# A change to a kernel

A Trainium2 kernel in Tile. Each change is traced through the code before it is run; then its result is given, and at the end why.

## The inputs

From the reference program:

~~~python
D_MODEL = 2048
BATCH = 1
SEQ = 512
DEPTH = 1
EPS = 1e-6
BLOCK = 128
NEG_INF = -1e30
MLA_HEADS = 8
MLA_NOPE = 128
MLA_ROPE = 64
MLA_V = 128
MLA_Q_RANK = 512
MLA_KV_RANK = 256
MLA_QK = MLA_NOPE + MLA_ROPE
ROPE_THETA = 10000.0
SWA_HEADS = 16
SWA_KV_HEADS = 2
SWA_HD = 64
SWA_GROUP = SWA_HEADS // SWA_KV_HEADS
WINDOW = 128
N_BUCKETS = 32
MAX_DISTANCE = 128
PEER_HEADS = 8
PEER_NKEYS = 128
PEER_N = PEER_NKEYS * PEER_NKEYS
PEER_DQ = 256
PEER_TOPK = 16
PEER_CHUNK = 64
MLA_OUT = MLA_HEADS * MLA_V
SWA_OUT = SWA_HEADS * SWA_HD
MIX_WIDTH = MLA_OUT + SWA_OUT
IN_SPLITS = (MLA_Q_RANK, MLA_KV_RANK, MLA_ROPE, SWA_HEADS * SWA_HD, SWA_KV_HEADS * SWA_HD, SWA_KV_HEADS * SWA_HD)
IN_COLS = sum(IN_SPLITS)
kernel_name = "hybrid_mla_swa_peer_block"
_drawn_inputs = setup_inputs
def setup_inputs(seed: int = 0) -> dict:
    key = jax.random.key(seed)
    ks = jax.random.split(key, 24)
    f32 = jnp.float32
    L = DEPTH
    def nrm(k, shape, scale):
        return jax.random.normal(k, shape, f32) * scale
    def gain(k, shape):
        return 1.0 + 0.05 * jax.random.normal(k, shape, f32)
    x = jax.random.normal(ks[0], (BATCH, SEQ, D_MODEL), f32)
    offset = jax.random.randint(ks[1], (BATCH, 1), 0, 1024, dtype=jnp.int32)
    positions = (offset + jnp.arange(SEQ, dtype=jnp.int32)[None, :]).astype(jnp.int32)
    return {
        "x": x,
        "positions": positions,
        "norm1_gain": gain(ks[2], (L, D_MODEL)),
        "w_in": nrm(ks[3], (L, D_MODEL, IN_COLS), D_MODEL ** -0.5),
        "q_a_gain": gain(ks[4], (L, MLA_Q_RANK)),
        "w_q_b": nrm(ks[5], (L, MLA_Q_RANK, MLA_HEADS * MLA_QK), MLA_Q_RANK ** -0.5),
        "kv_a_gain": gain(ks[6], (L, MLA_KV_RANK)),
        "w_kv_b": nrm(ks[7], (L, MLA_KV_RANK, MLA_HEADS * (MLA_NOPE + MLA_V)), MLA_KV_RANK ** -0.5),
        "mla_q_gain": gain(ks[8], (L, MLA_QK)),
        "mla_k_gain": gain(ks[9], (L, MLA_QK)),
        "swa_q_gain": gain(ks[10], (L, SWA_HD)),
        "swa_k_gain": gain(ks[11], (L, SWA_HD)),
        "swa_sinks": nrm(ks[12], (L, SWA_HEADS), 1.0),
        "rel_bias_table": nrm(ks[13], (N_BUCKETS, SWA_HEADS), 0.5),
        "group_out_gain": gain(ks[14], (L, MIX_WIDTH)),
        "w_out": nrm(ks[15], (L, MIX_WIDTH, D_MODEL), MIX_WIDTH ** -0.5),
        "norm2_gain": gain(ks[16], (L, D_MODEL)),
        "peer_w_q": nrm(ks[17], (L, D_MODEL, PEER_HEADS * PEER_DQ), D_MODEL ** -0.5),
        "peer_sub_keys": nrm(ks[18], (L, PEER_HEADS, 2, PEER_NKEYS, PEER_DQ // 2), (PEER_DQ // 2) ** -0.5),
        "peer_u": nrm(ks[19], (L, PEER_N, D_MODEL), D_MODEL ** -0.5),
        "peer_v": nrm(ks[20], (L, PEER_N, D_MODEL), 0.3),
    }
def setup_inputs(seed=0):
    import zlib
    import numpy as np
    out = dict(_drawn_inputs(seed))
    spreads = {}
    factors = {'swa_sinks': 3.629}
    for name, (base, spread) in spreads.items():
        noise = np.random.default_rng([zlib.crc32(name.encode()), seed]).standard_normal(out[name].shape)
        drawn = base * np.exp(spread * noise) if base else spread * noise
        out[name] = __import__('jax').numpy.asarray(drawn.astype(out[name].dtype))
    for name, factor in factors.items():
        out[name] = (out[name] * factor).astype(out[name].dtype)
    return out
~~~

## The kernel

This version passes the check below.

~~~python
import math
from contextlib import ExitStack
import numpy as np
import concourse.bass as bass
import concourse.tile as tile
from concourse import mybir
from concourse._compat import with_exitstack
F32 = mybir.dt.float32
F32R = mybir.dt.float32r
BF16 = mybir.dt.bfloat16
I32 = mybir.dt.int32
U32 = mybir.dt.uint32
AF = mybir.ActivationFunctionType
ALU = mybir.AluOpType
AX = mybir.AxisListType
PSUM = bass.MemoryType.PSUM
DRAM = bass.MemoryType.DRAM
D = 2048
S = 512
NT = S // 128
KC = D // 128
EPS = 1e-6
NEG = -1e30
HA, NOPE, ROPE, VD = 8, 128, 64, 128
QR, KVR = 512, 256
QK = NOPE + ROPE
HS, HD = 16, 64
NB, MAXD = 32, 128
PH, NK, TOPK = 8, 128, 16
SLOTS = PH * TOPK
TG = 128
TD = S - TG
SG = 8
NSG = NK // SG
GT = 16
WLO = 2
NEGBIG = -3.0e38
TWO_PI = 2.0 * math.pi
def bucket_starts():
    ex = NB // 2
    n = np.arange(1, MAXD + 1)
    large = ex + (np.log(n / ex) / math.log(MAXD / ex) * (NB - ex)).astype(np.int64)
    b = np.where(n < ex, n, np.minimum(large, NB - 1))
    return [int(n[b >= k].min()) for k in range(1, NB)]
@with_exitstack
def block_kernel(ctx, tc, x, positions, norm1_gain, w_in, q_a_gain, w_q_b, kv_a_gain, w_kv_b, mla_q_gain,
                 mla_k_gain, swa_q_gain, swa_k_gain, swa_sinks, rel_bias_table, group_out_gain, w_out,
                 norm2_gain, peer_w_q, peer_sub_keys, peer_u, peer_v, out, dbg=None):
    nc = tc.nc
    dbg = dbg or {}
    x, out = x[0], out[0]
    w_in, w_q_b, w_kv_b, w_out, w_pq = w_in[0], w_q_b[0], w_kv_b[0], w_out[0], peer_w_q[0]
    u_rows, v_rows = peer_u[0], peer_v[0]
    def rows(ap, off, n, parts=128):
        return bass.AP(tensor=ap.tensor, offset=ap.offset + off, ap=[[0, parts], [1, n]])
    def column(ap, off, n):
        return bass.AP(tensor=ap.tensor, offset=ap.offset + off, ap=[[1, n], [1, 1]])
    def pool(name, bufs=1, side=None, stack=ctx, **kw):
        return stack.enter_context(tc.tile_pool(name=name, bufs=bufs, side=side, reuse_waits="tile", **kw))
    consts = pool("consts")
    small = pool("small", bufs=6)
    psum = pool("psum", space=PSUM)
    dram = pool("dram", space=DRAM)
    wpool = pool("wpool", side="right")
    def acc_tile(name="acc"):
        return psum.tile([128, 512], F32, name=name, tag="acc", bufs=5)
    def tp_tile(name="tp"):
        return psum.tile([128, 512], F32, name=name, tag="tp", bufs=3)
    def probe(name, ap):
        if name in dbg:
            nc.sync.dma_start(dbg[name], ap)
    ident = consts.tile([128, 128], F32, name="ident")
    nc.gpsimd.memset(ident, 1.0)
    nc.gpsimd.affine_select(ident, ident, pattern=[[1, 128]], compare_op=ALU.is_equal, fill=0.0, base=0,
                            channel_multiplier=-1)
    identb = consts.tile([128, 128], BF16, name="identb")
    nc.vector.tensor_copy(identb, ident)
    causal = consts.tile([128, 128], BF16, name="causal")
    nc.gpsimd.memset(causal, 0.0)
    nc.gpsimd.affine_select(causal, causal, pattern=[[-1, 128]], compare_op=ALU.is_ge, fill=NEG, base=0,
                            channel_multiplier=1)
    band = consts.tile([128, 2, 2, 128], BF16, name="band")
    nc.gpsimd.memset(band, 0.0)
    for r in range(2):
        nc.gpsimd.affine_select(band[:, r, 0, :], band[:, r, 0, :], pattern=[[1, 128]],
                                compare_op=ALU.is_gt, fill=NEG, base=0, channel_multiplier=-1)
        nc.gpsimd.affine_select(band[:, r, 1, :], band[:, r, 1, :], pattern=[[-1, 128]],
                                compare_op=ALU.is_ge, fill=NEG, base=0, channel_multiplier=1)
    mhalf = consts.tile([128, 16], F32, name="mhalf")
    nc.gpsimd.memset(mhalf, -0.5)
    def gain_column(ap, off, n, name):
        t = consts.tile([128, 1], F32, name=name)
        for r in range(128 // n):
            nc.sync.dma_start(t[r * n:(r + 1) * n], column(ap, off, n))
        return t
    def gain_rows(p, ap, off, n, name):
        t = p.tile([128, n], F32, name=name)
        nc.sync.dma_start(t, rows(ap, off, n))
        return t
    def rsq(ss, n, width, post=1.0):
        r = small.tile([128, n], F32, name="rs", tag=f"rs{n}")
        nc.gpsimd.tensor_scalar(r, ss, 1.0 / (width * post * post), EPS / (post * post), op0=ALU.mult, op1=ALU.add)
        nc.gpsimd.tensor_tensor(r, r, mhalf[:, :n], op=ALU.pow)
        return r
    def split(hi, lo, src):
        nc.scalar.activation(hi, src, AF.Copy)
        return nc.vector.tensor_tensor(lo, src, hi.bitcast(F32), op=ALU.subtract)
    class Filler:
        def __init__(self):
            self.queue, self.credit = [], 0.0
        def add(self, gen):
            self.queue.append(gen)
        def run(self, budget):
            self.credit = min(self.credit + budget, 4.0)
            while self.queue and self.credit > 0:
                cost = next(self.queue[0], None)
                if cost is None:
                    self.queue.pop(0)
                else:
                    self.credit -= cost
        def drain(self):
            for g in self.queue:
                for _ in g:
                    pass
            self.queue = []
    filler = Filler()
    later = []
    def flush(n=None):
        for _ in range(len(later) if n is None else min(n, len(later))):
            later.pop(0)()
    def weights(src, k0, kn, c0, n):
        raw = wpool.tile([128, 2, 512], F32, name="wraw", bufs=4)
        hi = wpool.tile([128, 2, 512], F32R, name="whi", bufs=3)
        lo = wpool.tile([128, 2, 512], F32R, name="wlo", bufs=WLO)
        with tc.high_priority(offset=1500):
            nc.sync.dma_start(raw[:, :kn, :n],
                              src[k0 * 128:(k0 + kn) * 128, c0:c0 + n].rearrange("(k p) n -> p k n", p=128))
            split(hi[:, :kn, :n], lo[:, :kn, :n], raw[:, :kn, :n])
        return hi, lo
    def products(o, lhs, t, k0, kc, w, n):
        for k in range(2):
            kk = k0 + k
            nc.tensor.matmul(o, lhs(0, kk, t), w[0][:, k, :n], start=kk == 0, stop=False)
            nc.tensor.matmul(o, lhs(0, kk, t), w[1][:, k, :n], start=False, stop=False)
            nc.tensor.matmul(o, lhs(1, kk, t), w[0][:, k, :n], start=False, stop=kk == kc - 1)
    def gemm(lhs, kc, src, c0, n, evac, nt=NT, budget=0.0):
        acc = [acc_tile() for _ in range(nt)]
        for k0 in range(0, kc, 2):
            w = weights(src, k0, 2, c0, n)
            for t in range(nt):
                products(acc[t][:, :n], lhs, t, k0, kc, w, n)
                if k0 == kc - 2:
                    evac(t, acc[t])
            if k0 < kc - 2:
                flush(1)
            filler.run(budget)
    def blocks(pair):
        return lambda hl, kk, t: pair[hl][:, kk, t * 128:(t + 1) * 128]
    def transpose_split(src, n, th, tl, t):
        for c0 in range(0, n, 4):
            m = min(4, n - c0)
            tp = tp_tile()
            for c in range(m):
                nc.tensor.transpose(tp[:, c * 128:(c + 1) * 128], src[:, (c0 + c) * 128:(c0 + c + 1) * 128], ident)
            split(th[:, c0:c0 + m, t * 128:(t + 1) * 128], tl[:, c0:c0 + m, t * 128:(t + 1) * 128],
                  tp[:, :m * 128].rearrange("p (c q) -> p c q", c=m))
    lat_stack = ExitStack()
    lat = pool("lat", side="right", stack=lat_stack)
    qlT = [lat.tile([128, QR // 128, S], F32R, name=f"qlT{i}") for i in range(2)]
    kvT = [lat.tile([128, KVR // 128, S], F32R, name=f"kvT{i}") for i in range(2)]
    kpe = lat.tile([128, NT, ROPE], F32, name="kpe")
    sspe = lat.tile([128, NT], F32, name="sspe")
    qsT = [lat.tile([128, 4, S], F32, name=f"qsT{c}") for c in range(2)]
    ksT = lat.tile([128, 2, S], F32, name="ksT")
    vsw = lat.tile([128, NT, 2 * HD], F32, name="vsw")
    cost = lat.tile([128, NT, 32], F32, name="cost")
    sint = lat.tile([128, NT, 32], F32, name="sint")
    st1 = ExitStack()
    p1 = pool("p1", stack=st1)
    xT = [p1.tile([128, KC, S], F32R, name=f"xT{i}") for i in range(2)]
    st0 = ExitStack()
    p0 = pool("p0", bufs=2, stack=st0)
    for t in range(NT):
        xt = p0.tile([128, D], F32, name="xt")
        nc.sync.dma_start(xt, x[t * 128:(t + 1) * 128, :])
        if t == 0:
            g1 = p0.tile([128, D], F32, name="g1", bufs=1)
            nc.sync.dma_start(g1, rows(norm1_gain, 0, D))
        sqx = p0.tile([128, D], BF16, name="sqx", bufs=1)
        ss = small.tile([128, 1], F32, name="ss")
        nc.scalar.activation(sqx, xt, AF.Square, accum_out=ss)
        rs = rsq(ss, 1, D)
        nc.vector.scalar_tensor_tensor(xt, xt, rs, g1, op0=ALU.mult, op1=ALU.mult)
        transpose_split(xt, KC, xT[0], xT[1], t)
    st0.close()
    p1w = pool("p1w", bufs=2, stack=st1)
    qag = gain_rows(p1, q_a_gain, 0, QR, "qag")
    kvag = gain_rows(p1, kv_a_gain, 0, KVR, "kvag")
    kgr = gain_rows(lat, mla_k_gain, NOPE, ROPE, "kgr")
    qgr = gain_rows(lat, mla_q_gain, NOPE, ROPE, "qgr")
    sq_gain = gain_column(swa_q_gain, 0, HD, "sq_gain")
    sk_gain = gain_column(swa_k_gain, 0, HD, "sk_gain")
    mq_gain = gain_column(mla_q_gain, 0, NOPE, "mq_gain")
    mk_gain = gain_column(mla_k_gain, 0, NOPE, "mk_gain")
    sinks = gain_rows(consts, swa_sinks, 0, HS, "sinks")
    posi = p1.tile([128, NT], I32, name="posi")
    nc.sync.dma_start(posi, bass.AP(tensor=positions.tensor, offset=positions.offset, ap=[[1, 128], [128, NT]]))
    posf = p1.tile([128, NT], F32, name="posf")
    nc.vector.tensor_copy(posf, posi)
    invf = p1.tile([128, 32], F32, name="invf")
    half = ROPE // 2
    for i in range(half):
        nc.vector.memset(invf[:, i:i + 1], float(np.float32(10000.0) ** np.float32(-i / half)))
    def tables():
        ang = p1.tile([128, NT, 32], F32, name="ang")
        nc.vector.tensor_tensor(ang, posf[:, :, None].to_broadcast([128, NT, 32]),
                                invf[:, None, :].to_broadcast([128, NT, 32]), op=ALU.mult)
        kr = p1.tile([128, NT, 32], F32, name="kr")
        magic = 12582912.0
        nc.vector.tensor_scalar(kr, ang, 1.0 / TWO_PI, magic, op0=ALU.mult, op1=ALU.add)
        nc.vector.tensor_scalar(kr, kr, -magic, None, op0=ALU.add)
        c1 = 6.28125
        c2 = float(np.float32(round((TWO_PI - c1) * 2 ** 20) / 2 ** 20))
        c3 = float(np.float32(TWO_PI - c1 - c2))
        for c in (c1, c2, c3):
            nc.vector.scalar_tensor_tensor(ang, kr, -c, ang, op0=ALU.mult, op1=ALU.add)
        nc.vector.tensor_scalar(ang, ang, -math.pi, math.pi, op0=ALU.max, op1=ALU.min)
        nc.scalar.activation(sint, ang, AF.Sin)
        nc.scalar.activation(kr, ang, AF.Sin, scale=0.5)
        nc.vector.tensor_tensor(kr, kr, kr, op=ALU.mult)
        nc.vector.tensor_scalar(cost, kr, -2.0, 1.0, op0=ALU.mult, op1=ALU.add)
        yield 3.0
    filler.add(tables())
    def rope(eng, p, dst, src, cos, sin, shape):
        a = [p.tile(shape, F32, name=f"rope{i}", tag=f"rope{i}") for i in range(2)]
        nd = len(shape)
        def part(ap, i):
            return ap[:, :, :, i * 32:(i + 1) * 32] if nd == 4 else ap[:, :, i * 32:(i + 1) * 32]
        for i, op in ((0, ALU.subtract), (1, ALU.add)):
            eng.tensor_tensor(a[0], part(src, i), cos, op=ALU.mult)
            eng.tensor_tensor(a[1], part(src, 1 - i), sin, op=ALU.mult)
            eng.tensor_tensor(part(dst, i), a[0], a[1], op=op)
    def ev_q(t, ps):
        n = p1w.tile([128, QR], F32, name="latn", bufs=4)
        sq = p1w.tile([128, QR], F32, name="sq", tag="sq")
        ss = small.tile([128, 1], F32, name="ss")
        nc.scalar.activation(n, ps, AF.Copy)
        nc.scalar.activation(sq, n, AF.Square, accum_out=ss)
        rs = rsq(ss, 1, QR)
        nc.vector.scalar_tensor_tensor(n, n, rs, qag, op0=ALU.mult, op1=ALU.mult)
        later.append(lambda: transpose_split(n, QR // 128, qlT[0], qlT[1], t))
    kraw = p1.tile([128, NT, ROPE], F32, name="kraw")
    def ev_kv(t, ps):
        n = p1w.tile([128, QR], F32, name="latn", bufs=4)
        sq = p1w.tile([128, QR], F32, name="sq", tag="sq")
        ss = small.tile([128, 1], F32, name="ss")
        w = KVR + ROPE
        nc.scalar.activation(n[:, :w], ps[:, :w], AF.Copy)
        nc.scalar.activation(sq[:, :KVR], n[:, :KVR], AF.Square, accum_out=ss)
        nc.scalar.activation(sq[:, KVR:w], n[:, KVR:w], AF.Square, accum_out=sspe[:, t:t + 1])
        rs = rsq(ss, 1, KVR)
        nc.vector.tensor_tensor(kraw[:, t, :], n[:, KVR:w], kgr, op=ALU.mult)
        nc.vector.scalar_tensor_tensor(n[:, :KVR], n[:, :KVR], rs, kvag, op0=ALU.mult, op1=ALU.mult)
        later.append(lambda: transpose_split(n, KVR // 128, kvT[0], kvT[1], t))
    def head_rs(p, ps, nh, width, post=1.0):
        sq = p.tile([128, nh, width], F32, name="sq", tag="sq")
        nc.scalar.activation(sq, ps, AF.Square)
        ss = small.tile([128, nh], F32, name="hss", tag=f"hss{nh}")
        nc.vector.tensor_reduce(ss, sq, axis=AX.X, op=ALU.add)
        return rsq(ss, nh, width, post)
    def ev_ks(t, ps):
        n = p1w.tile([128, QR], F32, name="latn", bufs=4)
        nc.scalar.activation(n[:, :2 * HD], ps[:, :2 * HD], AF.Copy)
        nc.scalar.activation(vsw[:, t, :], ps[:, 2 * HD:4 * HD], AF.Copy)
        k3 = n[:, :2 * HD].rearrange("p (g d) -> p g d", g=2)
        rs = head_rs(p1w, k3, 2, HD)
        kn = n[:, 256:].rearrange("p (g r d) -> p g r d", g=2, r=2)
        for r in range(2):
            nc.vector.tensor_tensor(kn[:, :, r, :], k3, rs[:, :, None].to_broadcast([128, 2, HD]), op=ALU.mult)
        def rest():
            tp = tp_tile()
            for g in range(2):
                nc.tensor.transpose(tp[:, g * 128:(g + 1) * 128], n[:, 256 + g * 128:384 + g * 128], ident)
            nc.scalar.activation(ksT[:, :, t * 128:(t + 1) * 128], tp[:, :256].rearrange("p (g q) -> p g q", g=2),
                                 AF.Copy, scale=sk_gain)
        later.append(rest)
    def ev_qs(c):
        def f(t, ps):
            qn = p1w.tile([128, QR], F32, name="latn", bufs=4)
            nc.scalar.activation(qn, ps, AF.Copy)
            q3 = qn.rearrange("p (h d) -> p h d", h=8)
            rs = head_rs(p1w, q3, 8, HD, HD ** -0.5)
            nc.vector.tensor_tensor(q3, q3, rs[:, :, None].to_broadcast([128, 8, HD]), op=ALU.mult)
            def rest():
                tp = tp_tile()
                for j in range(4):
                    nc.tensor.transpose(tp[:, j * 128:(j + 1) * 128], qn[:, j * 128:(j + 1) * 128], ident)
                nc.scalar.activation(qsT[c][:, :, t * 128:(t + 1) * 128], tp.rearrange("p (j q) -> p j q", j=4),
                                     AF.Copy, scale=sq_gain)
            later.append(rest)
        return f
    PITCH = 128 * 128
    bias_d = dram.tile([1, 64 + NT * HS * PITCH], F32, name="bias_d")
    def bias():
        pb = p1
        starts = [-1e9] + bucket_starts()
        lor = pb.tile([128, 4, NB], F32, name="lor")
        for b in range(NB):
            nc.gpsimd.memset(lor[:, :, b:b + 1], float(starts[b]))
        tp = tp_tile()
        nc.tensor.transpose(tp[:, :128], lor.rearrange("p n b -> p (n b)"), ident)
        loc = pb.tile([128, 1], F32, name="loc")
        nc.scalar.activation(loc, tp[:, :1], AF.Copy)
        ppi = pb.tile([128, 256], I32, name="ppi")
        nc.gpsimd.memset(ppi[:32, :128], 0)
        for n in range(NT):
            lo = 128 if n == 0 else 0
            nc.sync.dma_start(ppi[n * 32:(n + 1) * 32, lo:], rows(positions, n * 128 - 128 + lo, 256 - lo, 32))
        pp = pb.tile([128, 256], F32, name="pp")
        nc.vector.tensor_copy(pp, ppi)
        thr = pb.tile([128, 128], F32, name="thr")
        nc.vector.tensor_scalar(thr, pp[:, 128:], loc, None, op0=ALU.subtract)
        tcur = pb.tile([128, NT * HS], F32, name="tcur")
        tprev = pb.tile([128, NT * HS], F32, name="tprev")
        nc.gpsimd.memset(tcur, 0.0)
        nc.gpsimd.memset(tprev, 0.0)
        for n in range(NT):
            nc.sync.dma_start(tcur[n * 32:(n + 1) * 32, n * HS:(n + 1) * HS], rel_bias_table)
            nc.sync.dma_start(tprev[n * 32 + 1:(n + 1) * 32, n * HS:(n + 1) * HS], rel_bias_table[:NB - 1, :])
        nc.vector.tensor_tensor(tcur, tcur, tprev, op=ALU.subtract)
        tpart = [pb.tile([128, NT * HS], BF16, name=f"tpart{i}") for i in range(3)]
        for i in range(3):
            nc.vector.tensor_copy(tpart[i], tcur)
            if i < 2:
                nc.vector.tensor_tensor(tcur, tcur, tpart[i], op=ALU.subtract)
        zpad = pb.tile([1, 64], F32, name="zpad")
        nc.gpsimd.memset(zpad, 0.0)
        nc.sync.dma_start(bias_d[:, :64], zpad)
        yield 2.0
        for q0 in range(0, 128, 8):
            ge = p1w.tile([128, 8, 128], BF16, name="ge")
            sl = pp[:, 1 + q0:2 + q0]
            nc.vector.tensor_tensor(ge, bass.AP(tensor=sl.tensor, offset=sl.offset, ap=[sl.ap[0], [1, 8], [1, 128]]),
                                    thr[:, q0:q0 + 8, None].to_broadcast([128, 8, 128]), op=ALU.is_le)
            yield 1.2
            bst = p1w.tile([64, 2, 512], F32, name="bst")
            for j in range(2):
                bp = tp_tile("bp")
                for i in range(3):
                    nc.tensor.matmul(bp[:64, :], tpart[i], ge[:, 4 * j:4 * j + 4].rearrange("p a b -> p (a b)"),
                                     start=i == 0, stop=i == 2)
                nc.scalar.activation(bst[:, j, :], bp[:64, :], AF.Copy)
            nc.sync.dma_start(bass.AP(tensor=bias_d.tensor, offset=bias_d.offset + 64 + q0 * 128,
                                      ap=[[PITCH, 64], [1, 1024]]), bst.rearrange("p a b -> p (a b)"))
            yield 0.2
    filler.add(bias())
    gemm(blocks(xT), KC, w_in, 0, QR, ev_q, budget=2.0)
    gemm(blocks(xT), KC, w_in, QR, KVR + ROPE, ev_kv, budget=2.0)
    filler.drain()
    rope(nc.gpsimd, p1, kpe, kraw, cost, sint, [128, NT, 32])
    c0 = QR + KVR + ROPE
    gemm(blocks(xT), KC, w_in, c0 + HS * HD, 4 * HD, ev_ks)
    for c in range(2):
        gemm(blocks(xT), KC, w_in, c0 + c * 512, 512, ev_qs(c))
    flush()
    st1.close()
    st2 = ExitStack()
    ocat_pool = pool("ocat", stack=st2)
    o_mla = ocat_pool.tile([128, NT, HA * VD], F32, name="o_mla")
    o_swa = ocat_pool.tile([128, NT, HS * HD], F32, name="o_swa")
    st3 = ExitStack()
    p2 = pool("p2", stack=st3)
    p2w = pool("p2w", bufs=2, stack=st3)
    class SlidingUnit:
        shared = {}
        def __init__(self, n, h0, r):
            self.n, self.h0, self.r = n, h0, r
            self.c, self.heads = h0 // 8, (h0 + r, h0 + 2 + r)
            self.lo = 128 if n == 0 else 0
            self.w = 256 - self.lo
            self.nk = self.w // 128
        def prefetch(self):
            n, lo = self.n, self.lo
            self.bt = p2w.tile([128, 2, 256], F32, name="bt", bufs=3)
            nc.sync.dma_start(self.bt[:, :, lo:], bass.AP(
                tensor=bias_d.tensor, offset=bias_d.offset + 64 + (n * HS + self.heads[0]) * PITCH - 1 + lo,
                ap=[[127, 128], [2 * PITCH, 2], [1, self.w]]))
        def scores(self):
            n, r, c, w, lo = self.n, self.r, self.c, self.w, self.lo
            if self.h0 == 0 and r == 0:
                self.shared[n] = [small.tile([128, HS], F32, name=x) for x in ("smx", "snmx", "sz")]
            mx, nmx, z = self.shared[n]
            ps = acc_tile("sc")
            ps3 = ps[:, :2 * w].rearrange("p (h k) -> p h k", h=2)
            nc.tensor.matmul(ps[:, :2 * w], identb, band[:, :, lo // 128:, :], start=True, stop=False)
            for i, h in enumerate(self.heads):
                nc.tensor.matmul(ps3[:, i, :], qsT[c][r * 64:(r + 1) * 64, h % 8 // 2, n * 128:(n + 1) * 128],
                                 ksT[r * 64:(r + 1) * 64, c, n * 128 - 128 + lo:(n + 1) * 128],
                                 start=False, stop=i == 1)
            lg = self.lg = p2w.tile([128, 2, 256], F32, name="lg", bufs=3)
            for i, h in enumerate(self.heads):
                nc.vector.tensor_tensor_reduce(out=lg[:, i, :w], in0=ps3[:, i, :], in1=self.bt[:, i, lo:],
                                               scale=1.0, scalar=sinks[:, h:h + 1], op0=ALU.add, op1=ALU.max,
                                               accum_out=mx[:, h:h + 1])
            a, b = self.heads
            nc.vector.tensor_scalar(nmx[:, a:b + 1:2], mx[:, a:b + 1:2], -1.0, None, op0=ALU.mult)
            for i, h in enumerate(self.heads):
                nc.scalar.activation(lg[:, i, :w], lg[:, i, :w], AF.Exp, bias=nmx[:, h:h + 1],
                                     accum_out=z[:, h:h + 1])
        def transposes(self):
            w, nk = self.w, self.nk
            tp = tp_tile()
            for i in range(2):
                for k in range(nk):
                    j = i * nk + k
                    nc.tensor.transpose(tp[:, j * 128:(j + 1) * 128], self.lg[:, i, k * 128:(k + 1) * 128], ident)
            self.pt = p2w.tile([128, 512], F32, name="spt", bufs=3)
            nc.vector.tensor_copy(self.pt[:, :2 * w], tp[:, :2 * w])
        def output(self):
            n, c, nk = self.n, self.c, self.nk
            first, last = self.h0 % 8 == 0 and self.r == 0, self.h0 % 8 == 4 and self.r == 1
            if first:
                self.shared[n, c] = acc_tile("so")
            po3 = self.shared[n, c].rearrange("p (h d) -> p h d", h=8)
            for i, h in enumerate(self.heads):
                for k in range(nk):
                    j = i * nk + k
                    nc.tensor.matmul(po3[:, h % 8, :], self.pt[:, j * 128:(j + 1) * 128],
                                     vsw[:, n - nk + 1 + k, c * HD:(c + 1) * HD], start=k == 0, stop=k == nk - 1)
            if last:
                mx, nmx, z = self.shared[n]
                hs = slice(c * 8, c * 8 + 8)
                es = small.tile([128, 8], F32, name="ses")
                nc.vector.tensor_tensor(es, sinks[:, hs], nmx[:, hs], op=ALU.add)
                nc.scalar.activation(es, es, AF.Exp)
                nc.vector.tensor_tensor(es, es, z[:, hs], op=ALU.add)
                rz = small.tile([128, 8], F32, name="srz")
                nc.vector.reciprocal(rz, es)
                nc.vector.tensor_tensor(o_swa[:, n, c * 512:(c + 1) * 512].rearrange("p (h d) -> p h d", h=8), po3,
                                        rz[:, :, None].to_broadcast([128, 8, HD]), op=ALU.mult)
    class LatentPair:
        def __init__(self, hp):
            self.hp = hp
        def project(self):
            hp = self.hp
            qn = p2w.tile([128, NT, 2, QK], F32, name="qn", bufs=1)
            kn = p2w.tile([128, NT, 2, NOPE], F32, name="kn", bufs=1)
            kr = p2w.tile([128, NT, 2, ROPE], F32, name="krr", bufs=1)
            qro = p2w.tile([128, NT, 2, ROPE], F32, name="qro", bufs=1)
            vm = self.vm = p2w.tile([128, NT, 2, VD], F32, name="vm")
            self.qT = p2w.tile([128, 3, S], F32, name="qT")
            self.kT = p2w.tile([128, 3, S], F32, name="kT")
            n = 2 * QK
            wq = [weights(w_q_b, k0, 2, hp * n, n) for k0 in range(0, QR // 128, 2)]
            for t in range(NT):
                ps = acc_tile()
                for i, w in enumerate(wq):
                    products(ps[:, :n], blocks(qlT), t, 2 * i, QR // 128, w, n)
                q3 = ps[:, :n].rearrange("p (h d) -> p h d", h=2)
                rs = head_rs(p2w, q3, 2, QK)
                nc.vector.tensor_tensor(qn[:, t], q3, rs[:, :, None].to_broadcast([128, 2, QK]), op=ALU.mult)
                yield
            qr = qn[:, :, :, NOPE:]
            for t in range(NT):
                nc.gpsimd.tensor_tensor(qr[:, t], qr[:, t], qgr[:, None, :].to_broadcast([128, 2, ROPE]), op=ALU.mult)
            rope(nc.gpsimd, p2, qro, qr, cost[:, :, None, :].to_broadcast([128, NT, 2, 32]),
                 sint[:, :, None, :].to_broadcast([128, NT, 2, 32]), [128, NT, 2, 32])
            n = 2 * (NOPE + VD)
            wk = weights(w_kv_b, 0, 2, hp * n, n)
            for t in range(NT):
                ps = acc_tile()
                products(ps, blocks(kvT), t, 0, 2, wk, n)
                k3 = ps.rearrange("p (h d) -> p h d", h=2)
                sq = p2w.tile([128, 2, NOPE], F32, name="sq", tag="sq")
                nc.scalar.activation(sq, k3[:, :, :NOPE], AF.Square)
                ss = small.tile([128, 2], F32, name="hss", tag="hss2")
                nc.vector.tensor_reduce(ss, sq, axis=AX.X, op=ALU.add)
                nc.vector.tensor_scalar(ss, ss, sspe[:, t:t + 1], None, op0=ALU.add)
                rs = rsq(ss, 2, QK)
                nc.scalar.activation(vm[:, t], k3[:, :, NOPE:], AF.Copy)
                nc.vector.tensor_tensor(kn[:, t], k3[:, :, :NOPE],
                                        rs[:, :, None].to_broadcast([128, 2, NOPE]), op=ALU.mult)
                nc.gpsimd.tensor_tensor(kr[:, t], kpe[:, t:t + 1, :].to_broadcast([128, 2, ROPE]),
                                        rs[:, :, None].to_broadcast([128, 2, ROPE]), op=ALU.mult)
                yield
            for dst, nat, pe, g in ((self.qT, qn, qro, mq_gain), (self.kT, kn, kr, mk_gain)):
                for j in range(3):
                    tp = tp_tile()
                    for t in range(NT):
                        src = nat[:, t, j, :NOPE] if j < 2 else pe[:, t].rearrange("p h d -> p (h d)")
                        nc.tensor.transpose(tp[:, t * 128:(t + 1) * 128], src, ident)
                    if j < 2:
                        nc.scalar.activation(dst[:, j, :], tp, AF.Copy, scale=g)
                    else:
                        nc.vector.tensor_copy(dst[:, j, :], tp)
                    yield
    class LatentUnit:
        def __init__(self, pair, b, r):
            self.pair, self.b, self.r = pair, b, r
            self.w = (b + 1) * 128
        def prefetch(self):
            pass
        def scores(self):
            b, r, w, qT, kT = self.b, self.r, self.w, self.pair.qT, self.pair.kT
            scale = QK ** -0.5
            qs = slice(b * 128, (b + 1) * 128)
            ps = acc_tile("ms")
            nc.tensor.matmul(ps[:, :w], qT[:, r, qs], kT[:, r, :w], start=True, stop=False)
            nc.tensor.matmul(ps[:, :w], qT[r * 64:(r + 1) * 64, 2, qs], kT[r * 64:(r + 1) * 64, 2, :w],
                             start=False, stop=False)
            nc.tensor.matmul(ps[:, qs], identb, causal, start=False, stop=True)
            mx = small.tile([128, 1], F32, name="mmx")
            nc.vector.tensor_reduce(mx, ps[:, :w], axis=AX.X, op=ALU.max)
            nm = small.tile([128, 1], F32, name="mnm")
            nc.vector.tensor_scalar(nm, mx, -scale, None, op0=ALU.mult)
            z = small.tile([128, 1], F32, name="mz")
            self.pe = p2w.tile([128, S], F32, name="mpe", bufs=3)
            nc.scalar.activation(self.pe[:, :w], ps[:, :w], AF.Exp, bias=nm, scale=scale, accum_out=z)
            self.rz = small.tile([128, 1], F32, name="mrz")
            nc.vector.reciprocal(self.rz, z)
        def transposes(self):
            tp = tp_tile()
            for k in range(self.b + 1):
                nc.tensor.transpose(tp[:, k * 128:(k + 1) * 128], self.pe[:, k * 128:(k + 1) * 128], ident)
            self.pt = p2w.tile([128, S], F32, name="mpt")
            nc.vector.tensor_copy(self.pt[:, :self.w], tp[:, :self.w])
        def output(self):
            b, r, h = self.b, self.r, 2 * self.pair.hp + self.r
            po = acc_tile("mo")
            for k in range(b + 1):
                nc.tensor.matmul(po[:, :VD], self.pt[:, k * 128:(k + 1) * 128], self.pair.vm[:, k, r, :],
                                 start=k == 0, stop=k == b)
            nc.scalar.activation(o_mla[:, b, h * VD:(h + 1) * VD], po[:, :VD], AF.Copy, scale=self.rz)
    pairs = [LatentPair(i) for i in range(HA // 2)]
    units, filling = [], []
    for step in range(5):
        m = [LatentUnit(pairs[step - 1], b, r) for b in range(NT) for r in range(2)] if step else []
        w = [SlidingUnit(step, h0, r) for h0 in range(0, HS, 4) for r in range(2)] if step < 4 else []
        both = [u for pair in zip(m, w) for u in pair] if m and w else m + w
        pieces = pairs[step].project() if step < 4 else None
        units += both
        filling += [(pieces, i, len(both)) for i in range(len(both))]
    done = {}
    NPIECE = 2 * NT + 6
    units[0].prefetch()
    units[1].prefetch()
    for k in range(len(units) + 2):
        if k < len(units):
            if k + 2 < len(units):
                units[k + 2].prefetch()
            units[k].scores()
            pieces, i, n = filling[k]
            if pieces is not None:
                while done.get(pieces, 0) < -(-NPIECE * (i + 1) // n):
                    next(pieces, None)
                    done[pieces] = done.get(pieces, 0) + 1
                if i == n - 1:
                    for _ in pieces:
                        pass
        if 1 <= k <= len(units):
            units[k - 1].transposes()
        if k >= 2:
            units[k - 2].output()
    st3.close()
    lat_stack.close()
    xst = ExitStack()
    xpool = pool("xpool", side="right", stack=xst)
    xT = [xpool.tile([128, KC, S], F32R, name=f"xT{i}", tag=f"xT{i}") for i in range(2)]
    p3 = pool("p3", stack=st2)
    gout = gain_rows(p3, group_out_gain, 0, D, "gout")
    junk = p3.tile([128, HA * VD], BF16, name="junk")
    for t in range(NT):
        for i, o in enumerate((o_mla, o_swa)):
            ss = small.tile([128, 1], F32, name="ss")
            nc.scalar.activation(junk, o[:, t, :], AF.Square, accum_out=ss)
            rs = rsq(ss, 1, 1024)
            nc.vector.scalar_tensor_tensor(o[:, t, :], o[:, t, :], rs, gout[:, i * 1024:(i + 1) * 1024],
                                           op0=ALU.mult, op1=ALU.mult)
            transpose_split(o[:, t, :], 8, xT[0][:, i * 8:(i + 1) * 8], xT[1][:, i * 8:(i + 1) * 8], t)
    st2.close()
    hpool = pool("hpool")
    h = [hpool.tile([128, D], F32, name=f"h{t}") for t in range(NT)]
    for t in range(NT):
        nc.sync.dma_start(h[t], x[t * 128:(t + 1) * 128, :])
    for c in range(4):
        def ev_out(t, ps):
            nc.vector.tensor_tensor(h[t][:, c * 512:(c + 1) * 512], ps, h[t][:, c * 512:(c + 1) * 512], op=ALU.add)
        gemm(blocks(xT), KC, w_out, c * 512, 512, ev_out)
    probe("h0", h[0])
    xst.close()
    rpool = pool("rpool")
    xn0 = rpool.tile([128, D], F32, name="xn0")
    gate0 = rpool.tile([128, SLOTS], F32, name="gate0")
    eidx0 = rpool.tile([128, SLOTS], I32, name="eidx0")
    stx = ExitStack()
    xtp = pool("xtp", stack=stx)
    xTd = [xtp.tile([128, KC, TD], F32R, name=f"xTd{i}") for i in range(2)]
    st4 = ExitStack()
    p4 = pool("p4", stack=st4)
    st5 = ExitStack()
    p5 = pool("p5", side="right", stack=st5)
    xT0 = [p5.tile([128, KC, 128], F32R, name=f"xT0{i}") for i in range(2)]
    st6 = ExitStack()
    p5n = pool("p5n", side="right", stack=st6)
    g2 = gain_rows(p5n, norm2_gain, 0, D, "g2")
    for t in range(NT):
        sqx = p5n.tile([128, D], BF16, name="sqx")
        n2 = xn0 if t == 0 else p5n.tile([128, D], F32, name="n2")
        ss = small.tile([128, 1], F32, name="ss")
        nc.scalar.activation(sqx, h[t], AF.Square, accum_out=ss)
        rs = rsq(ss, 1, D)
        nc.vector.scalar_tensor_tensor(n2, h[t], rs, g2, op0=ALU.mult, op1=ALU.mult)
        if t == 0:
            transpose_split(n2, KC, xT0[0], xT0[1], 0)
        else:
            transpose_split(n2, KC, xTd[0], xTd[1], t - 1)
    st6.close()
    p4w = pool("p4w", bufs=2, stack=st4)
    skT = p4.tile([128, 2 * PH, NK], F32, name="skT")
    sks = peer_sub_keys[0].rearrange("h p n d -> n (h p) d")
    for j in range(0, 2 * PH, 4):
        skn = p4w.tile([128, 4, 128], F32, name="skn")
        nc.sync.dma_start(skn, sks[:, j:j + 4, :])
        tp = tp_tile()
        for i in range(4):
            nc.tensor.transpose(tp[:, i * 128:(i + 1) * 128], skn[:, i, :], ident)
        nc.scalar.activation(skT[:, j:j + 4, :], tp.rearrange("p (i n) -> p i n", i=4), AF.Copy)
    iot = consts.tile([128, 128], F32, name="iot")
    nc.gpsimd.iota(iot, pattern=[[1, 128]], base=0, channel_multiplier=0, allow_small_or_imprecise_dtypes=True)
    ijs = [xtp.tile([128, 2, PH, TOPK], F32, name=f"ij{t}") for t in range(NT)]
    exs = [xtp.tile([128, PH, TOPK], F32, name=f"ex{t}") for t in range(NT)]
    def top16(vals, mv, mi):
        nc.vector.max(out=mv[:, :8], in_=vals)
        nc.vector.max_index(out=mi[:, :8], in_max=mv[:, :8], in_values=vals)
        nc.vector.match_replace(out=vals, in_to_replace=mv[:, :8], in_values=vals, imm_value=-3.0e38)
        nc.vector.max(out=mv[:, 8:], in_=vals)
        nc.vector.max_index(out=mi[:, 8:], in_max=mv[:, 8:], in_values=vals)
    def route(t, c, sc):
        hs = slice(2 * c, 2 * c + 2)
        sv = p4w.tile([128, 2, 2, TOPK], F32, name="sv")
        si = p4w.tile([128, 2, 2, TOPK], U32, name="si")
        for j in range(4):
            top16(sc[:, j, :], sv[:, j // 2, j % 2, :], si[:, j // 2, j % 2, :])
            yield 1.0
        sif = p4w.tile([128, 2, 2, TOPK], F32, name="sif")
        nc.gpsimd.tensor_copy(sif, si)
        cand = p4w.tile([128, 2, TOPK, TOPK], F32, name="cand")
        nc.gpsimd.tensor_tensor(cand, sv[:, :, 0, :, None].to_broadcast([128, 2, TOPK, TOPK]),
                                sv[:, :, 1, None, :].to_broadcast([128, 2, TOPK, TOPK]), op=ALU.add)
        tv = p4w.tile([128, 2, TOPK], F32, name="tv")
        ti = p4w.tile([128, 2, TOPK], U32, name="ti")
        yield 0.0
        for hh in range(2):
            top16(cand[:, hh].rearrange("p a b -> p (a b)"), tv[:, hh, :], ti[:, hh, :])
            yield 1.7
        ab = p4w.tile([128, 2, 2, TOPK], U32, name="ab")
        nc.vector.tensor_scalar(ab[:, 0], ti, 4, None, op0=ALU.logical_shift_right)
        nc.vector.tensor_scalar(ab[:, 1], ti, 15, None, op0=ALU.bitwise_and)
        abf = p4w.tile([128, 2, 2, TOPK], F32, name="abf")
        nc.vector.tensor_copy(abf, ab)
        yield 0.4
        oh = p4w.tile([128, 2, 2, TOPK, TOPK], F32, name="oh")
        nc.vector.tensor_tensor(oh.rearrange("p r h s a -> p (r h s) a"),
                                abf.rearrange("p r h s -> p (r h s)")[:, :, None].to_broadcast([128, 4 * TOPK, TOPK]),
                                iot[:, None, :TOPK].to_broadcast([128, 4 * TOPK, TOPK]), op=ALU.is_equal)
        for r in range(2):
            nc.gpsimd.tensor_tensor(oh[:, r], oh[:, r], sif[:, :, r, None, :].to_broadcast([128, 2, TOPK, TOPK]),
                                    op=ALU.mult)
        nc.vector.tensor_tensor(exs[t][:, hs], tv, tv[:, :, 0:1].to_broadcast([128, 2, TOPK]), op=ALU.subtract)
        yield 1.3
        def finish():
            nc.vector.tensor_reduce(ijs[t][:, :, hs], oh, axis=AX.X, op=ALU.add)
        pending.append(finish)
        if len(pending) > 1:
            pending.pop(0)()
            yield 1.2
    pending = []
    def settle():
        while pending:
            pending.pop(0)()
        yield 1.2
    def weigh(t, dst):
        e = exs[t]
        nc.scalar.activation(e, e, AF.Exp)
        z = small.tile([128, PH], F32, name="gz")
        nc.vector.tensor_reduce(z, e, axis=AX.X, op=ALU.add)
        rz = small.tile([128, PH], F32, name="grz")
        nc.vector.reciprocal(rz, z)
        nc.vector.tensor_tensor(dst.rearrange("p (h s) -> p h s", h=PH), e,
                                rz[:, :, None].to_broadcast([128, PH, TOPK]), op=ALU.mult)
    def stationary(hl, kk, t):
        return xT0[hl][:, kk, :] if t == 0 else xTd[hl][:, kk, (t - 1) * 128:t * 128]
    def ev_pq(c):
        def f(t, ps):
            pq = p4w.tile([128, 512], F32, name="pq", bufs=4)
            nc.scalar.activation(pq, ps, AF.Copy)
            pqT = p4w.tile([128, 4, 128], F32, name="pqT")
            def turn():
                tp = tp_tile()
                for j in range(4):
                    nc.tensor.transpose(tp[:, j * 128:(j + 1) * 128], pq[:, j * 128:(j + 1) * 128], ident)
                nc.scalar.activation(pqT, tp.rearrange("p (j q) -> p j q", j=4), AF.Copy)
            def score():
                sp = tp_tile("sps")
                for j in range(4):
                    nc.tensor.matmul(sp[:, j * 128:(j + 1) * 128], pqT[:, j, :], skT[:, c * 4 + j, :], start=True,
                                     stop=True)
                sc = p4w.tile([128, 4, NK], F32, name="sc", bufs=4)
                nc.scalar.activation(sc, sp.rearrange("p (j n) -> p j n", j=4), AF.Copy)
                filler.add(route(t, c, sc))
            if later:
                last = later.pop()
                later.append(lambda: (last(), turn()))
            else:
                later.append(turn)
            later.append(score)
        return f
    for c in range(4):
        gemm(stationary, KC, w_pq, c * 512, 512, ev_pq(c), budget=3.6)
    st5.close()
    acts_d = dram.tile([NK, 128, TD], F32, name="acts_d")
    gates_d = dram.tile([NSG, 128, TD * SG], F32, name="gates_d")
    mixp = pool("mixp", bufs=2, side="right")
    u_tiles, u_parts = {}, {}
    def u_turn(n):
        if n >= 4 * NK:
            return
        e, j = divmod(n, 4)
        if j % 2 == 0:
            raw = wpool.tile([128, 8, 128], F32, name="wraw", bufs=4)
            with tc.high_priority(offset=600):
                nc.sync.dma_start(raw.rearrange("p k d -> p (k d)"),
                                  u_rows[e * 128:(e + 1) * 128, j * 512:(j + 2) * 512])
            u_tiles[n // 2] = raw, [wpool.tile([128, 8, 128], F32R, name=x, bufs=b)
                                    for x, b in (("whi", 3), ("wlo", WLO))]
        raw, hl = u_tiles[n // 2]
        k0 = j % 2 * 4
        tp = tp_tile()
        for k in range(4):
            nc.tensor.transpose(tp[:, k * 128:(k + 1) * 128], raw[:, k0 + k, :], ident)
        split(hl[0][:, k0:k0 + 4, :], hl[1][:, k0:k0 + 4, :], tp.rearrange("p (k e) -> p k e", k=4))
    def u_block(e, budget, pace=0.0):
        pa = acc_tile("pa")
        for j in range(4):
            n = 4 * e + j
            u_turn(n + 2)
            hl = u_tiles[n // 2][1]
            for k in range(4):
                kk = j * 4 + k
                hi, lo = hl[0][:, j % 2 * 4 + k, :], hl[1][:, j % 2 * 4 + k, :]
                nc.tensor.matmul(pa[:, :TD], hi, xTd[0][:, kk, :], start=kk == 0, stop=False)
                nc.tensor.matmul(pa[:, :TD], hi, xTd[1][:, kk, :], start=False, stop=False)
                nc.tensor.matmul(pa[:, :TD], lo, xTd[0][:, kk, :], start=False, stop=kk == KC - 1)
            filler.run(budget)
            gatherer.run(pace)
        ga = mixp.tile([128, TD], F32, name="ga")
        nc.scalar.activation(ga, pa[:, :TD], AF.Gelu_apprx_tanh)
        nc.sync.dma_start(acts_d[e], ga)
    def first_tokens():
        weigh(0, gate0)
        nc.vector.scalar_tensor_tensor(eidx0.rearrange("p (h s) -> p h s", h=PH), ijs[0][:, 0], float(NK),
                                       ijs[0][:, 1], op0=ALU.mult, op1=ALU.add)
        yield 0.6
    def dense_gates():
        slT = [gb.tile([128, TD], F32, name=f"slT{r}") for r in range(2)]
        gT = [gb.tile([128, TD], F32R, name=f"gT{r}") for r in range(2)]
        for t in range(1, NT):
            ts = slice((t - 1) * 128, t * 128)
            gt = gb.tile([128, SLOTS], F32, name="gt")
            weigh(t, gt)
            tp = tp_tile()
            for r in range(2):
                nc.tensor.transpose(tp[:, r * 128:(r + 1) * 128], ijs[t][:, r].rearrange("p h s -> p (h s)"), ident)
            nc.tensor.transpose(tp[:, 256:384], gt, ident)
            for r in range(2):
                nc.scalar.activation(slT[r][:, ts], tp[:, r * 128:(r + 1) * 128], AF.Copy)
            split(gT[0][:, ts], gT[1][:, ts], tp[:, 256:384])
            yield 1.0
            for t0 in range(ts.start, ts.stop, GT):
                stage = gb.tile([128, NSG, GT, SG], F32, name="stage", bufs=2)
                for tb in range(0, GT, 4):
                    oh = []
                    for i in range(4):
                        c = slice(t0 + tb + i, t0 + tb + i + 1)
                        oj = gb.tile([128, NK], F32R, name="oj", bufs=4)
                        nc.gpsimd.tensor_scalar(oj, iot, slT[1][:, c], None, op0=ALU.is_equal)
                        oi = gb.tile([128, 2, NK], F32R, name="oi", bufs=5)
                        for r in range(2):
                            nc.vector.tensor_scalar(oi[:, r, :], iot, slT[0][:, c], gT[r][:, c].bitcast(F32),
                                                    op0=ALU.is_equal, op1=ALU.mult)
                        oh.append((oj, oi))
                    yield 2.2
                    gps = acc_tile("gps")
                    for i, (oj, oi) in enumerate(oh):
                        for r in range(2):
                            nc.tensor.matmul(gps[:, i * 128:(i + 1) * 128], oj, oi[:, r, :], start=r == 0, stop=r == 1)
                    for i in range(4):
                        nc.scalar.activation(stage[:, :, tb + i, :],
                                             gps[:, i * 128:(i + 1) * 128].rearrange("p (g e) -> p g e", e=SG), AF.Copy)
                nc.sync.dma_start(
                    bass.AP(tensor=gates_d.tensor, offset=gates_d.offset + t0 * SG,
                            ap=[[TD * SG, 128], [128 * TD * SG, NSG], [1, GT * SG]]),
                    stage.rearrange("p g t e -> p g (t e)"))
    def gathered():
        a = gp.tile([128, SLOTS], F32, name="a")
        w = gp.tile([128, SLOTS], F32, name="w")
        fetched = {}
        def fetch(i):
            if i < 2 * SLOTS:
                gt = fetched[i] = gp.tile([128, D], F32, name="gt", bufs=4)
                s = i % SLOTS
                nc.gpsimd.indirect_dma_start(out=gt, out_offset=None, in_=u_rows if i < SLOTS else v_rows,
                                             in_offset=bass.IndirectOffsetOnAxis(ap=eidx0[:, s:s + 1], axis=0))
        for i in range(3):
            fetch(i)
        for i in range(2 * SLOTS):
            fetch(i + 3)
            gt, s = fetched.pop(i), i % SLOTS
            if i < SLOTS:
                nc.vector.tensor_tensor_reduce(out=scr, in0=gt, in1=xn0, scale=1.0, scalar=0.0, op0=ALU.mult,
                                               op1=ALU.add, accum_out=a[:, s:s + 1])
            else:
                nc.vector.scalar_tensor_tensor(h[0], gt, w[:, s:s + 1], h[0], op0=ALU.mult, op1=ALU.add)
            if i == SLOTS - 1:
                nc.scalar.activation(w, a, AF.Gelu_apprx_tanh)
                nc.vector.tensor_tensor(w, w, gate0, op=ALU.mult)
            yield 2.3
        nc.sync.dma_start(out[:128, :], h[0])
    gatherer = Filler()
    u_turn(0)
    u_turn(1)
    e = 0
    while filler.queue or later:
        flush(4)
        u_block(e, 1.2)
        e += 1
    filler.add(settle())
    filler.add(first_tokens())
    filler.drain()
    st4.close()
    gp = pool("gp", side="right")
    scr = gp.tile([128, D], BF16, name="scr")
    gatherer.add(gathered())
    stg = ExitStack()
    gb = pool("gb", stack=stg)
    filler.add(dense_gates())
    while e < NK:
        u_block(e, 0.5, 0.63)
        e += 1
    filler.drain()
    stg.close()
    stx.close()
    dp = pool("dp")
    def gate_tile(g):
        if g < NSG:
            gg = dp.tile([128, TD, SG], F32, name="gg", bufs=2)
            nc.sync.dma_start(gg, gates_d[g].rearrange("j (t e) -> j t e", e=SG))
            gts[g] = gg
    def w_block(e):
        if e >= NK:
            return
        g, i = divmod(e, SG)
        if i == 0:
            gate_tile(g + 1)
        wg = dp.tile([128, TD], F32, name="wg", bufs=3)
        nc.sync.dma_start(wg, acts_d[e])
        nc.vector.tensor_tensor(wg, wg, gts[g][:, :, i], op=ALU.mult)
        wb[e] = [dp.tile([128, TD], F32R, name=x, bufs=SG + 4) for x in ("wh", "wl")]
        split(wb[e][0], wb[e][1], wg)
    gts, wb = {}, {}
    gate_tile(0)
    for e in range(SG):
        w_block(e)
    for g in range(NSG):
        for c in range(4):
            acc = [acc_tile() for _ in range(NT - 1)]
            for k0 in range(0, SG, 2):
                w = weights(v_rows[g * SG * 128:(g + 1) * SG * 128], k0, 2, c * 512, 512)
                for t in range(NT - 1):
                    products(acc[t], lambda hl, kk, t: wb[g * SG + kk][hl][:, t * 128:(t + 1) * 128], t, k0, SG, w, 512)
                    if k0 == SG - 2:
                        hc = h[t + 1][:, c * 512:(c + 1) * 512]
                        nc.vector.tensor_tensor(hc, acc[t], hc, op=ALU.add)
                nxt = (g + 1) * SG
                if k0 == 0 and c < 3:
                    w_block(nxt + c)
                if c == 3:
                    for x in {0: (3, 4), 2: (5,), 4: (6,), 6: (7,)}[k0]:
                        w_block(nxt + x)
                gatherer.run(1.15)
    gatherer.drain()
    for t in range(1, NT):
        nc.sync.dma_start(out[t * 128:(t + 1) * 128, :], h[t])
_INS = ["x", "positions", "norm1_gain", "w_in", "q_a_gain", "w_q_b", "kv_a_gain", "w_kv_b", "mla_q_gain",
        "mla_k_gain", "swa_q_gain", "swa_k_gain", "swa_sinks", "rel_bias_table", "group_out_gain", "w_out",
        "norm2_gain", "peer_w_q", "peer_sub_keys", "peer_u", "peer_v"]
_OUTS = [((1, S, D), "float32")]
def kernel(**inputs):
    import concourse.bacc as _bacc
    from concourse.bass_utils import run_bass_kernel_spmd as _run
    nc = _bacc.Bacc("TRN2", target_bir_lowering=False, num_devices=1)
    arrays, args = {}, []
    for name in _INS:
        a = np.ascontiguousarray(inputs[name])
        arrays[f"in_{name}_dram"] = a
        args.append(nc.dram_tensor(f"in_{name}_dram", a.shape, mybir.dt.from_np(a.dtype), kind="ExternalInput").ap())
    for i, (shape, dtype) in enumerate(_OUTS):
        dt = mybir.dt.from_np(np.dtype(dtype))
        args.append(nc.dram_tensor(f"out_{i}_dram", shape, dt, kind="ExternalOutput").ap())
    with tile.TileContext(nc) as tc:
        block_kernel(tc, *args)
    r = _run(nc, [arrays], core_ids=[0])
    return r.results[0]["out_0_dram"]
~~~

## The check

Each version is built for the chip and then run in the instruction-level simulator with its race detector on. The run must end, and the outputs must be finite and agree with the reference within bounds. A version can fail by a data race, a semaphore race, a deadlock, NaN or inf, wrong values, a read of memory that it has not written, or a refusal by the build. The simulator fills memory that was never written with NaN and refuses most reads of bytes that still belong to an earlier tile. Tile gives a tile its slot at its first write; tiles of one tag take their slots in the order in which the code first writes them, while other ready work may be reordered; a deadlock over slots is found when the kernel is built. The race detector takes semaphore waits and drains, with what follows from them, as order. Queue order serves between TensorE's matmuls and transposes, except in the row-tile case below; on another engine it does not order a compute instruction's write after an earlier compute instruction's read, whatever the distance. It also counts as data races, when nothing orders them, two engines on one PSUM bank and 32-partition quadrant, reads included; two matmuls from different row tiles of one tiling mode into one bank and quadrant; and two Pool instructions in which different Q7 cores both read or both write the same 16 partitions, the cores being counted from each operand's start partition. A wait on an engine's compute instruction covers its earlier compute instructions. Most reads of SBUF or PSUM bytes last written under another tensor's name are refused, padding included.

## Change 1, to the kernel above

~~~diff
--- before.py
+++ after.py
@@ -104,7 +104,7 @@
         return r
     def split(hi, lo, src):
         nc.scalar.activation(hi, src, AF.Copy)
-        return nc.vector.tensor_tensor(lo, src, hi.bitcast(F32), op=ALU.subtract)
+        mark[0] = nc.vector.tensor_tensor(lo, src, hi.bitcast(F32), op=ALU.subtract)
     class Filler:
         def __init__(self):
             self.queue, self.credit = [], 0.0
@@ -113,7 +113,8 @@
         def run(self, budget):
             self.credit = min(self.credit + budget, 4.0)
             while self.queue and self.credit > 0:
-                cost = next(self.queue[0], None)
+                with tc.issue_after(mark[0].ins):
+                    cost = next(self.queue[0], None)
                 if cost is None:
                     self.queue.pop(0)
                 else:
@@ -123,6 +124,7 @@
                 for _ in g:
                     pass
             self.queue = []
+    mark = [None]
     filler = Filler()
     later = []
     def flush(n=None):
@@ -880,7 +882,7 @@
                     products(acc[t], lambda hl, kk, t: wb[g * SG + kk][hl][:, t * 128:(t + 1) * 128], t, k0, SG, w, 512)
                     if k0 == SG - 2:
                         hc = h[t + 1][:, c * 512:(c + 1) * 512]
-                        nc.vector.tensor_tensor(hc, acc[t], hc, op=ALU.add)
+                        mark[0] = nc.vector.tensor_tensor(hc, acc[t], hc, op=ALU.add)
                 nxt = (g + 1) * SG
                 if k0 == 0 and c < 3:
                     w_block(nxt + c)
~~~

### Trace

1. The diff, hunk by hunk.
- Hunk 1: `split` no longer returns the VectorE subtract and stores it in `mark[0]`. No operand changes.
- Hunk 2: `Filler.run` wraps `next(self.queue[0], None)` in `tc.issue_after(mark[0].ins)`. This touches both `filler` and `gatherer`. `drain` is unchanged.
- Hunk 3: `mark = [None]` is created before `filler`.
- Hunk 4: the `hc` add in the last loop is also stored in `mark[0]`.

2. Is the return value of `split` used? The callers in `weights`, `transpose_split`, `u_turn`, `dense_gates` and `w_block` all use it as a bare statement, so nothing receives `None`.

3. Is `mark` bound in time? The first `split` call is in the `xt` loop (`transpose_split(xt, KC, xT[0], xT[1], t)`), after `mark = [None]`. The first `run` with a non-empty queue is in `gemm(..., ev_q, budget=2.0)`, after `weights` has called `split`. `mark[0]` holds an instruction by then.

4. What the edge does. `issue_after` adds a NoSync edge to the marked instruction from each instruction the block traces on that engine, here VectorE. The marked instruction is always traced before the block, so every new edge points backwards in trace order. When `dense_gates` calls `split(gT[0]..., gT[1]...)` inside a block, `mark[0]` is rebound, but the open `with` already evaluated the older instruction. The next piece then follows the `gT` subtract, again an earlier one.

5. Can a slot cycle form? A cycle needs the marked subtract to wait for a slot whose release depends on a filler instruction traced later. The subtract writes `lo`, reads `hi` and its source. The main tags are checked below.

6. `gemm` on `w_in`. The mark is either the `wlo` write (`WLO = 2`) or a flushed `transpose_split` writing `qlT`/`kvT`. At k0=0, 6 and 14 the `wlo` tile takes the slot of the tile two calls back, whose readers are `products` already traced. Those need `acc` slots: four per gemm out of five, released by `evac`. The `tp` tile of a flushed split is allocated and read within one call. `bias()` allocates `tp` and `bp` and reads them before its next `yield`. No release of these slots waits on a later piece.

7. `gemm` on `w_pq` with `route`. The mark is the `wlo` write, since `turn` and `score` use plain copies. `route` uses `p4w` tiles only. The `pqT` and `pq` tiles are read by deferred `later` closures on TensorE and ScalarE, which receive no new edge. A `score` write of `sc` (bufs=4) may wait for an older `route`; that route's VectorE work now follows a `wlo` subtract traced before it, whose chain is `products` and `acc`. An `acc` release needs the `pq` copy, which needs a `pq` slot freed by an earlier `turn`. `flush(1)` runs 7 times per gemm against 5 queued closures (turn, three merged score-and-turn, score), so all are traced before the next evacuations. On `sc`: with `budget=3.6` per k0, 8 trips give about 29 credits. One route costs 4+3.4+0.4+1.3+1.2 = 10.3, so four cost 41 and a backlog grows. If a `sc` write has readers of its slot traced later, the ScalarE copy holds a `tp` bank until then. A later `turn` could stall if the other two `tp` slots are held too. In gemm c=3 the scores of c=2 are flushed: by then 8 routes (82 credits) were queued against roughly 50 spent, so about 3 to 4 remain unfinished while 4 new `sc` tiles arrive. Slot reuse does therefore reach forward in trace.

8. Does the mark depend on such a stalled `sc`? `sc` number 8 to 11 need routes 4 to 7 to finish their four `top16` reads. In c=3 those pieces follow `wlo` subtracts, which need `products` of c=3, which need `acc` freed by the `pq` copies of c=2 (tiles 8 to 11), which needed `turn` of c=1 only. That is free of the stall. After the gemms, `flush(4)` traces `sc` 12 to 14, needing routes 8 to 10.

9. Running the count. `sc` arrivals fall at trips k0=2,4,6,8 of the next gemm. Credit spent is about 25 in c=1 (from k0=2), 29 in c=2 and 29 in c=3, total 83: routes 0 to 7 done, route 8 barely begun. `flush(4)` allocates `tp` in order: turn, sp12, turn, sp13, turn, sp14, turn. Then `u_block(0)` calls `u_turn(2)`, whose `tp` follows these. `sp13` and `sp14` hold two banks until `sc` 13 and 14 are written, which needs routes 9 and 10. The third bank serves turn, then `u_turn(2)`, `u_turn(3)` and on. Routes 9 and 10 run from `filler.run(1.2)` after those `u_turn` subtracts. With one free bank these proceed if any free slot may be taken. But `sp12` waits on route 8: its first reads are traced in c=3 only if credit allows, and its remaining `top16` pieces follow `u_turn(2)`. At about 83 against 82.4, route 8 has at most one or two of four pieces traced. Then sp12, sp13, sp14 hold all three `tp` banks, the following turn and `u_turn(2)` get none, and route 8's rest now waits on that subtract.

10. The data operands are unchanged, so no race or value fault arises. The cycle route 8 → `u_turn(2)` subtract → `tp` slot → `sc` 12 → route 8 rests on a close credit count. The forecast is a deadlock found at build.

Verdict before the run: it deadlocks (chance of passing: 30 in 100).

### Result

The version deadlocked.

~~~text
DeadlockException: Deadlock detected!
Tile wraw_7911 (needed by I-7912, InstDMACopy from kernel.py::734) is waiting for a slot of tag 'wraw' (without tag= or offset=, a tile's tag is its name) of pool 'wpool' (bufs=4); all of that tag's slots are held by wraw_7684, wraw_7742, wraw_7800, wraw_7853.
Tile sc_7649 (needed by I-7650, InstActivation from kernel.py::711) is waiting for a slot of tag 'sc' (without tag= or offset=, a tile's tag is its name) of pool 'p4w' (bufs=4); all of that tag's slots are held by sc_7260, sc_7321, sc_7385, sc_7443.
Tile tp_7677 (needed by I-7678, InstMatmult from kernel.py::703) is waiting for a slot of tag 'tp' (without tag= or offset=, a tile's tag is its name) of pool 'psum' (bufs=3); all of that tag's slots are held by sps_7644, sps_7657, sps_7670.
If the tiles on a line above must be live at the same time, raise bufs= for their tag or give some of them another tag.
  line 912, in kernel: with tile.TileContext(nc) as tc:
~~~

## Trying a fix

Steps 9 and 10 found it: `sc_7649` is `sc` 12 and waits for the slots of `sc` 8 to 11; `sps_7644`, `sps_7657` and `sps_7670` fill `tp`, and `turn` 15 waits as `tp_7677`. A repair can keep the routes' VectorE work from following `u_turn` while scores wait.

~~~diff
--- before.py
+++ after.py
@@ -741,5 +741,8 @@
         for k in range(4):
             nc.tensor.transpose(tp[:, k * 128:(k + 1) * 128], raw[:, k0 + k, :], ident)
+        prior = mark[0]
         split(hl[0][:, k0:k0 + 4, :], hl[1][:, k0:k0 + 4, :], tp.rearrange("p (k e) -> p k e", k=4))
+        if not gatherer.queue:
+            mark[0] = prior
     def u_block(e, budget, pace=0.0):
         pa = acc_tile("pa")
~~~

Until `gathered` is queued, the mark stays at the last `wlo` subtract of the `w_pq` gemm, which needs none of the waiting `tp` banks, so routes 8 to 15 can free `sc`. Later pieces again follow the newest `mark[0]`; their slot reuse (`oi`, `oj`, `stage`, `gt`) reaches only readers traced earlier. No space is added. What remains is a fault in that later part, which the failed build never reached. Chance of passing: 88 in 100.

The patched version passed the check.

The run confirms that freezing the mark in `u_turn` while `gatherer.queue` is empty removes the cycle and leaves no other fault that the check finds; the patched version was not run on a chip. The patch cures the fault. It gives up part of the change: the routes' pieces in the first `u_block` calls follow the older `wlo` subtract, not the newest `u_turn` one. The code shows no second place to mend.

## Why change 1 failed

The rule comes from the message and the check: a tile waits for a free slot of its tag, tiles of one tag are first written in code order, and a cycle over slots stops the build. The kernel before the change has the same backlog of routes, but its `top16` reads have no edge to the `u_turn` subtract that was traced before them and can be scheduled ahead of it.

On a chip. The build stops while the instructions are being ordered, so no program exists and nothing reaches a chip.

The trace in hindsight. Steps 9 and 10 decided it. Some numbers in the trace are false. Step 7, "8 routes (82 credits)", and step 9, "against 82.4": the first route skips the `yield 1.2`, so the cost is 9.1 + 7 × 10.3 = 81.2. Step 7, "roughly 50 spent": 25.6 + 28.8 = 54.4, leaving three routes unfinished. The grant is 4 + 22 × 3.6 = 83.2, and the 2.0 credits left give route 8 two pieces, as step 9 allows, or three if rounding leaves the credit above zero, still short of four. Step 7's "`route` uses `p4w` tiles only" is false too, without effect: it also reads `iot` and writes `exs` and `ijs`, each of which has a slot of its own. Step 4's "The next piece then follows the `gT` subtract" is false for `t` of 2 and 3, also without effect: a run there starts with at most 0.5 credits and the piece costs 1.0, so the next piece comes in a later run and follows a newer `u_turn` subtract, which is still an earlier instruction. The patched version leaves the backlog after the gemms as it is and moves the routes' edge from the `u_turn` subtract back to the last `wlo` subtract.

To carry over. When a change orders deferred generator work after a recent instruction, find each tag whose slot is released by that deferred work, count the backlog in budget units, and check whether the marked instruction needs a slot held by something waiting on that release.
